# A change to a kernel

A Trainium2 kernel in raw Bass. Each change is traced through the code before it is run; then its result is given, and at the end why.

## The inputs

From the reference program:

~~~python
D_MODEL = 1024
BATCH = 1
SEQ = 512
DEPTH = 1
DEC_BATCH = 1
DEC_SEQ = 1024
PAST_LEN = 128
A_WIDTH = D_MODEL
A_GROUPS = 8
A_GROUP_CH = A_WIDTH // A_GROUPS
CHUNK = 128
HEAD_DIM = 128
N_Q_HEADS = D_MODEL // HEAD_DIM
N_KV_HEADS = 2
WINDOW = 128
BLOCK = 128
ROPE_THETA = 10000.0
Q_W = N_Q_HEADS * HEAD_DIM
KV_W = N_KV_HEADS * HEAD_DIM
IN_W = 2 * A_WIDTH + Q_W + 2 * KV_W + 2 * D_MODEL
SPLITS = (A_WIDTH, 2 * A_WIDTH, 2 * A_WIDTH + Q_W, 2 * A_WIDTH + Q_W + KV_W,
          2 * A_WIDTH + Q_W + 2 * KV_W, 2 * A_WIDTH + Q_W + 2 * KV_W + D_MODEL)
N_GROUPS = 4
EXPERTS_PER_GROUP = 8
N_EXPERTS = N_GROUPS * EXPERTS_PER_GROUP
TOP_K = 2
D_EXPERT = 512
MOE_BLOCK = 128
EPS = 1e-6
NEG = -1e30
kernel_name = "hybrid_sgmlp_swa_hmoe_encoder"
_drawn_inputs = setup_inputs
def setup_inputs(seed: int = 0) -> dict:
    key = jax.random.key(seed)
    ks = jax.random.split(key, 24)
    f32 = jnp.float32
    L = DEPTH
    def nrm(k, shape, scale):
        return jax.random.normal(k, shape, f32) * scale
    def gain(k, shape):
        return 1.0 + 0.01 * jax.random.normal(k, shape, f32)
    return {
        "x_prompt": nrm(ks[0], (BATCH, SEQ, D_MODEL), 1.0),
        "x_sample": nrm(ks[1], (DEC_BATCH, DEC_SEQ, D_MODEL), 1.0),
        "norm_mix_g": gain(ks[2], (L, D_MODEL)),
        "w_in": nrm(ks[3], (L, D_MODEL, IN_W), D_MODEL ** -0.5),
        "norm_v_g": gain(ks[4], (L, A_WIDTH)),
        "w_spatial": nrm(ks[5], (L, A_GROUPS, CHUNK, CHUNK), CHUNK ** -0.5),
        "b_spatial": 1.0 + nrm(ks[6], (L, A_GROUPS, CHUNK), 0.02),
        "q_norm_g": gain(ks[7], (L, HEAD_DIM)),
        "k_norm_g": gain(ks[8], (L, HEAD_DIM)),
        "sink": nrm(ks[9], (L, N_Q_HEADS), 0.5),
        "w_proj_a": nrm(ks[10], (L, A_WIDTH, D_MODEL), A_WIDTH ** -0.5),
        "w_proj_b": nrm(ks[11], (L, Q_W, D_MODEL), Q_W ** -0.5),
        "w_out": nrm(ks[12], (L, D_MODEL, D_MODEL), D_MODEL ** -0.5),
        "norm_ffn_g": gain(ks[13], (L, D_MODEL)),
        "w_router_group": nrm(ks[14], (L, D_MODEL, N_GROUPS), D_MODEL ** -0.5),
        "b_router_group": nrm(ks[15], (L, N_GROUPS), 0.01),
        "w_router_expert": nrm(ks[16], (L, D_MODEL, N_EXPERTS), D_MODEL ** -0.5),
        "b_router_expert": nrm(ks[17], (L, N_EXPERTS), 0.01),
        "w_gate_e": nrm(ks[18], (L, N_EXPERTS, D_MODEL, D_EXPERT), D_MODEL ** -0.5),
        "w_up_e": nrm(ks[19], (L, N_EXPERTS, D_MODEL, D_EXPERT), D_MODEL ** -0.5),
        "w_down_e": nrm(ks[20], (L, N_EXPERTS, D_EXPERT, D_MODEL), D_EXPERT ** -0.5),
    }
def setup_inputs(seed=0):
    import zlib
    import numpy as np
    out = dict(_drawn_inputs(seed))
    spreads = {}
    factors = {'norm_mix_g': 2.896,
     'norm_v_g': 4.546,
     'b_spatial': 3.83,
     'q_norm_g': 8.0,
     'k_norm_g': 8.0,
     'sink': 8.0,
     'norm_ffn_g': 2.959,
     'b_router_group': 26.302,
     'b_router_expert': 3.642}
    for name, (base, spread) in spreads.items():
        noise = np.random.default_rng([zlib.crc32(name.encode()), seed]).standard_normal(out[name].shape)
        drawn = base * np.exp(spread * noise) if base else spread * noise
        out[name] = __import__('jax').numpy.asarray(drawn.astype(out[name].dtype))
    for name, factor in factors.items():
        out[name] = (out[name] * factor).astype(out[name].dtype)
    return out
~~~

## The kernel

This version passes the check below. Parts that the changes do not touch are left out, as marked.

~~~python
from contextlib import ExitStack
import numpy as np
import concourse.bass as bass
from concourse import mybir
F32 = mybir.dt.float32
F32R = mybir.dt.float32r
I32 = mybir.dt.int32
ALU = mybir.AluOpType
ACT = mybir.ActivationFunctionType
AX_X = mybir.AxisListType.X
P = 128
D = 1024
KT = D // P
HD = 128
NH, NKV = 8, 2
REP = NH // NKV
S_PROMPT, S_SAMPLE = 512, 1024
T = S_PROMPT + S_SAMPLE
G = 512
NG = T // G
GT = G // P
NT = T // P
# ... lines 23 to 31 stand in the diff
U0, V0, Q0, K0, VA0, GA0, GB0 = 0, 1024, 2048, 3072, 3328, 3584, 4608
PANELS = [("w_in", K0, 256), ("w_in", VA0, 256), ("w_in", Q0, 512), ("w_in", Q0 + 512, 512),
          ("w_in", GB0, 512), ("w_in", GB0 + 512, 512), ("w_proj_b", 0, 512), ("w_proj_b", 512, 512),
          ("w_in", V0, 512), ("w_in", V0 + 512, 512), ("w_in", U0, 512), ("w_in", U0 + 512, 512),
          ("w_in", GA0, 512), ("w_in", GA0 + 512, 512), ("w_proj_a", 0, 512), ("w_proj_a", 512, 512),
# ... lines 37 to 41 left out
NRAW = 3
NU = NH * GT
SCALE = float(HD) ** -0.5
def mixers(nc, a):
    with ExitStack() as ctx:
        base = nc.sbuf_base + (-nc.sbuf_base) % 64
        arena = {"at": base}
        def place(name, shape, dt, at=None):
# ... lines 50 to 88 left out
        junk, _ = place("junk", [P, D], F32, T2)
# ... lines 90 to 92 left out
        ident, _ = place("ident", [P, P], F32)
# ... lines 94 to 100 left out
        half, _ = place("half", [P, 8], F32)
# ... lines 102 to 110 left out
        aux = [ctx.enter_context(nc.psum_tensor(f"aux{i}", [P, 512], F32)) for i in range(4)]
        def sem(name):
            return ctx.enter_context(nc.semaphore(name))
        raw_in = [sem(f"raw_in{i}") for i in range(NRAW)]
        w_hi_done, w_split, out_ready = sem("w_hi_done"), sem("w_split"), sem("out_ready")
        const_in, const_set, ws_in, ws_ps, ws_done = sem("const_in"), sem("const_set"), sem("ws_in"), sem("ws_ps"), sem("ws_done")
        x_in, xh_in, table_in, bsp_in, x2_in = sem("x_in"), sem("xh_in"), sem("table_in"), sem("bsp_in"), sem("x2_in")
# ... lines 118 to 131 left out
        x2_done, y_out = sem("x2_done"), sem("y_out")
        pool_step, dve_step, settled = sem("pool_step"), sem("dve_step"), sem("settled")
        def quarter(i):
            p, q = divmod(i % QPG, NQ)
            name, c, n = PANELS[p]
            src = a[name][256 * q:256 * q + 256, c:c + n].rearrange("(k p) c -> p k c", p=P)
            buf = raw[i % NRAW][:, 0:2 * n].rearrange("p (k c) -> p k c", k=2)
            return src, buf, w_hi[p % 2][:, 2 * q:2 * q + 2, 0:n], w_lo[p % 2][:, 2 * q:2 * q + 2, 0:n]
        with nc.Block() as block:
            @block.sync
            def _(sp):
                sp.dma_start(ident, a["ident"]).then_inc(const_in, 16)
                sp.dma_start(g_mix, a["norm_mix_g"]).then_inc(const_in, 16)
                for i in range(NRAW):
                    src, buf, _, _ = quarter(i)
# ... lines 147 to 150 left out
                with sp.Fori(0, NG) as g:
                    for i in range(QPG):
                        sp.wait_ge(w_split, g * QPG + (i + 1))
                        src, buf, _, _ = quarter(i + NRAW)
                        sp.dma_start(buf, src).then_inc(raw_in[(i + NRAW) % NRAW], 16)
                sp.wait_ge(w_split, NG * QPG + 1)
                src, buf, _, _ = quarter(NRAW)
                sp.dma_start(buf, src).then_inc(raw_in[0], 16)
            @block.tensor
            def _(pe):
# ... lines 161 to 173 left out
                def transpose_h(g, k, ahead):
                    bank = take(k % 4, g, hT_done, KT, ahead * KT + k + 1)
                    for t in range(GT):
                        mm = pe.transpose(bank[:, t * P:(t + 1) * P], xn[:, t, k * P:(k + 1) * P], ident)
                    mm.then_inc(hT_ps, 1)
                def transpose_halo(g, ahead):
                    for b in range(2):
                        bank = take(b, g, hx_done, 2, 2 * ahead + b + 1)
                        for k in range(4):
                            c = (4 * b + k) * P
                            mm = pe.transpose(bank[:, k * P:(k + 1) * P], xh[:, c:c + P], ident)
# ... lines 185 to 615 left out
            def _(pool):
# ... lines 617 to 625 left out
                    def link():
                        counted["n"] += 1
                        return g * PER_BODY + (base + counted["n"])
# ... lines 629 to 644 left out
                with pool.Fori(0, NG) as g:
# ... lines 646 to 695 left out
                    for c in range(KT):
# ... lines 697 to 699 left out
                        if c >= 4:
                            pool.wait_ge(tanh_a, g * KT + (c - 3))
                            settle()
                            pool.tensor_scalar(sga[:, c - 4, :], sga[:, c - 4, :], 0.5, 0.5, ALU.mult, ALU.add).then_inc(sga_ready, 1)
                    for c in range(4, KT):
                        pool.wait_ge(tanh_a, g * KT + (c + 1))
                        settle()
                        pool.tensor_scalar(sga[:, c, :], sga[:, c, :], 0.5, 0.5, ALU.mult, ALU.add).then_inc(sga_ready, 1)
                    for c in range(KT):
                        pool.wait_ge(ya_gated, g * KT + (c + 1))
                        pool.tensor_tensor(tmp[c % 2], tmp[c % 2], sgb[:, c, :], ALU.add).then_inc(m_ready, 1)
# ... lines 711 to 713 left out
                    pool.dma_start(x2, a["x_all"][bass.ds(g * G, G), :].rearrange("(t p) d -> p t d", p=P)).then_inc(x2_in, 16)
                    load_group(g + 1, g * G + G, g * G + 2 * G)
                    pool.wait_ge(ssx_ready, g * 5 + 10)
                    rms(rsx[:, 0:5], ssx[:, 0:5], 5, D, link).then_inc(rsx_ready, 1)
                    for t in range(GT):
                        pool.wait_ge(x2_done, g * 8 + (8 + 4 + t + 1))
                        settle()
                        for dst in (a["y"], a["x2s"]):
# ... lines 722 to 747 stand in the diff
        prod = sb("r_prod", [P, NT, NE])
        esel, s8 = sb("r_esel", [P, NT, EPG]), sb("r_s8", [P, NT, EPG])
        oh = [sb(f"r_oh{k}", [P, NT, EPG]) for k in range(2)]
        m = [sb(f"r_m{k}", [P, NT]) for k in range(2)]
        dif, ratio, den = sb("r_dif", [P, NT]), sb("r_ratio", [P, NT]), sb("r_den", [P, NT])
        A = [sb(f"r_A{k}", [P, NT, NE]) for k in range(2)]
# ... lines 754 to 843 stand in the diff
                act.activation(ratio, dif, ACT.Exp).then_inc(ratio_done, 1)
            @block.vector
            def _(dve):
                n = [0]
                def link(ins):
                    n[0] += 1
                    ins.then_inc(step, 1)
                    dve.wait_ge(step, n[0])
                def over(ap, n_):
                    return ap.unsqueeze(2).to_broadcast([P, NT, n_])
                def across(ap):
                    return ap.unsqueeze(1).to_broadcast([P, NT, ap.shape[-1]])
                dve.memset(zero, 0.0).then_inc(zero_set, 1)
                dve.memset(onesr, 1.0)
# ... lines 858 to 870 stand in the diff
                    link(dve.tensor_reduce(top, vals, AX_X, ALU.max))
                    link(dve.tensor_tensor(scratch, vals, over(top, width), ALU.is_equal))
                    link(dve.scalar_tensor_tensor(out=scratch, in0=scratch, scalar=-100.0, in1=across(cst[:, 0, 0:width]),
                                                  op0=ALU.mult, op1=ALU.add))
# ... lines 875 to 877 left out
                dve.tensor_tensor(s4, gl, over(gmax, N_GROUPS), ALU.subtract).then_inc(gsub_ready, 1)
# ... lines 879 to 885 left out
                dve.tensor_tensor(dif, m[1], m[0], ALU.subtract).then_inc(dif_ready, 1)
# ... lines 887 to 891 left out
                dve.sem_inc(A_ready, 1)
                dve.wait_ge(eg_done, 1)
                link(dve.reduce_sum(gsum, eg, AX_X))
                link(dve.reciprocal(gp, gsum))
# ... lines 896 to 964 stand in the diff
        xT = sb("e_xT", [P, KT, P])
        th, hid, hidT = sb("e_th", [P, DE]), sb("e_hid", [P, DE]), sb("e_hidT", [P, DE // P, P])
        yo = sb("e_yo", [P, D])
# ... lines 968 to 976 stand in the diff
        ss_done, rs_done, shifted, pstep, settled = (
            sem("e_ss_done"), sem("e_rs_done"), sem("e_shifted"), sem("e_pstep"), sem("e_settled"))
# ... lines 979 to 1015 stand in the diff
                pe.wait_ge(const_in, 32)
                def turn_x(i):
                    pe.wait_ge(x_in, (i + 1) * 16)
                    for b in range(2):
                        for k in range(4):
                            c = (4 * b + k) * P
                            mm = pe.transpose(ps_x[b][:, k * P:(k + 1) * P], xg[:, c:c + P], ident)
                        mm.then_inc(x_ps, 1)
                def gate_up(i):
                    pe.wait_ge(xT_done, i * 2 + 2)
                    for w, ps, w_in, done in ((wg, ps_g, wg_in, g_ps), (wu, ps_u, wu_in, u_ps)):
                        for k in range(KT):
                            if k % 4 == 0:
                                pe.wait_ge(w_in[k // 4], (i + 1) * 16)
                            mm = pe.matmul(ps[:], xT[:, k, :], w[:, k, :], start=(k == 0), stop=(k == KT - 1))
                            if k % 4 == 3:
                                mm.then_inc(done, 1)
                def down(i):
                    pe.wait_ge(hidT_done, i + 1)
                    for k in range(DE // P):
                        if k % 2 == 0:
                            pe.wait_ge(wd_in[k // 2], (i + 1) * 16)
                        for h in range(2):
                            mm = pe.matmul(ps_y[h][:], hidT[:, k, :], wd[:, k, h * 512:(h + 1) * 512], start=(k == 0),
# ... lines 1040 to 1042 left out
                def turn_hidden(i):
                    pe.wait_ge(hid_done, i + 1)
                    for k in range(DE // P):
                        mm = pe.transpose(ps_h[:, k * P:(k + 1) * P], hid[:, k * P:(k + 1) * P], ident)
# ... lines 1047 to 1085 left out
            def _(dve):
# ... lines 1087 to 1095 left out
                def glu(i):
# ... lines 1097 to 1099 left out
                    dve.wait_ge(u_ps, i * 2 + 2)
                    dve.scalar_tensor_tensor(out=hid, in0=th, scalar=hrs2, in1=ps_u[:], op0=ALU.mult, op1=ALU.mult).then_inc(hid_done, 1)
                def weigh(i):
                    dve.wait_ge(y_ps, i * 2 + 6)
                    dve.wait_ge(shifted, i + 1)
                    for h in range(2):
                        dve.tensor_scalar(yo[:, h * 512:(h + 1) * 512], ps_y[h][:], prv[:, 1:2], None, ALU.mult).then_inc(yo_done, 1)
# ... lines 1107 to 1112 left out
                    weigh(i - 1)
                weigh(n - 1)
            @block.gpsimd
            def _(pool):
# ... lines 1117 to 1131 stand in the diff
                    pool.indirect_dma_start(xg, None, a["x2s"], bass.IndirectOffsetOnAxis(ap=nxt[:, 0:1].bitcast(I32), axis=0)).then_inc(x_in, 16)
                def root(i, link):
                    pool.wait_ge(ss_done, i + 1)
                    pool.sem_inc(settled, 1)
                    pool.tensor_scalar(ms, ss, 1.0 / D, EPS, ALU.mult, ALU.add).then_inc(pstep, 1)
                    pool.wait_ge(pstep, link(1))
                    pool.tensor_tensor(rs, ms, half, ALU.pow).then_inc(pstep, 1)
                    pool.wait_ge(pstep, link(2))
                    pool.sem_inc(settled, 1)
                    pool.tensor_scalar(hrs, rs, 0.5, 1.0, ALU.mult, ALU.mult).then_inc(pstep, 1)
                    pool.wait_ge(pstep, link(3))
                    pool.tensor_tensor(hrs2, hrs, rs, ALU.mult).then_inc(rs_done, 1)
# ... lines 1144 to 1171 stand in the diff
                    pool.wait_ge(yo_done, i * 2 + 2)
                    pool.sem_inc(settled, 1)
# ... lines 1174 to 1180 stand in the diff
                scatter()
                pool.wait_ge(y_out, n * 16 + 16)
_WEIGHTS = ["norm_mix_g", "w_in", "norm_v_g", "w_spatial", "b_spatial", "q_norm_g", "k_norm_g", "sink", "w_proj_a",
            "w_proj_b", "w_out", "norm_ffn_g", "w_router_group", "b_router_group", "w_router_expert",
            "b_router_expert", "w_gate_e", "w_up_e", "w_down_e"]
def tables():
    half = HD // 2
# ... lines 1188 to 1192 left out
    for g in range(NG + 1):
        start = max(g - 1, 0) * G
        length = S_PROMPT if g == 0 else S_SAMPLE
        for t in range(5):
            ang = (start + t * P + np.arange(P)).astype(np.float32)[:, None] * inv[None, :]
            rope[g, :, t, 0], rope[g, :, t, 1] = np.cos(ang), np.sin(ang)
# ... lines 1199 to 1209 stand in the diff
    import concourse.bacc as bacc
    from concourse.bass_utils import run_bass_kernel_spmd
    xp, xs = np.asarray(x_prompt)[0], np.asarray(x_sample)[0]
    w = {name: np.asarray(weights[name])[0] for name in _WEIGHTS}
# ... lines 1214 to 1221 left out
    nc = bacc.Bacc("TRN2", target_bir_lowering=False, num_devices=1, dynamic_dma_scratch_size=4096)
    a = {}
    for name in arrays:
        arrays[name] = np.ascontiguousarray(arrays[name])
# ... lines 1226 to 1237 stand in the diff
~~~

## The check

Each version is built for the chip and then run in the instruction-level simulator with its race detector on. The run must end, and the outputs must be finite and agree with the reference within bounds. A version can fail by a data race, a semaphore race, a deadlock, NaN or inf, wrong values, a read of memory that it has not written, or a refusal by the build. The simulator fills memory that was never written with NaN and refuses most reads of bytes that still belong to an earlier tile. The race detector takes semaphore waits and drains, with what follows from them, as order. Queue order serves between TensorE's matmuls and transposes, except in the row-tile case below; on another engine it does not order a compute instruction's write after an earlier compute instruction's read, whatever the distance. It also counts as data races, when nothing orders them, two engines on one PSUM bank and 32-partition quadrant, reads included; two matmuls from different row tiles of one tiling mode into one bank and quadrant; and two Pool instructions in which different Q7 cores both read or both write the same 16 partitions, the cores being counted from each operand's start partition. A wait on an engine's compute instruction covers its earlier compute instructions. Most reads of SBUF or PSUM bytes last written under another tensor's name are refused, padding included.

## Change 1, to the kernel above

~~~diff
--- before.py
+++ after.py
@@ -23,9 +23,9 @@
 N_GROUPS, EPG = 4, 8
 NE = N_GROUPS * EPG
 DE = 512
-CAP = T
 MAXB = 2 * T // P + NE
 NTAB = MAXB + 8
+TW = 3
 EPS = 1e-6
 NEG = -1e30
 BIG = 3e38
@@ -722,26 +722,28 @@
                             pool.dma_start(dst[bass.ds(g * G + t * P, P), :], x2[:, t, :]).then_inc(y_out, 16)
                     pool.wait_ge(y_out, g * 2 * GT * 16 + 2 * GT * 16)
                 assert counted["n"] == PER_BODY, counted
-def route(nc, a):
+def route(nc, a, held):
     with ExitStack() as ctx:
         def sb(name, shape, dt=F32):
             return ctx.enter_context(nc.sbuf_tensor(name, shape, dt))[...]
         def sem(name):
             return ctx.enter_context(nc.semaphore(name))
+        NR = N_GROUPS + NE
+        NX = NT // 2
         x = sb("r_x", [P, NT, D])
         junk = sb("r_junk", [P, D])
-        h2T = sb("r_h2T", [P, 2, KT, G])
-        w_r = sb("r_w", [P, KT, N_GROUPS + NE])
-        bias = sb("r_bias", [P, N_GROUPS + NE])
+        xT = sb("r_xT", [P, 4, KT, P])
+        w_r = sb("r_w", [P, KT, NR])
+        bias = sb("r_bias", [P, NR])
         g_ffn = sb("r_g", [P, KT])
         ident, upper, ones = sb("r_ident", [P, P]), sb("r_upper", [P, P]), sb("r_ones", [P, P])
-        cst = sb("r_cst", [P, 2, EPG + NE])
-        ids = sb("r_ids", [P, NT], I32)
-        pad = sb("r_pad", [P, CAP * NE // P, 2])
+        cst = sb("r_cst", [P, 2, EPG])
+        row = sb("r_row", [P, P])
+        ids, pad_id = sb("r_ids", [P, NT]), sb("r_pad_id", [P, 1])
         zero = sb("r_zero", [P, D])
-        half = sb("r_half", [P, NT])
+        half = sb("r_half", [P, GT])
         ss, rs = sb("r_ss", [P, NT]), sb("r_rs", [P, NT])
-        logits = sb("r_logits", [P, NT, N_GROUPS + NE])
+        logits = sb("r_logits", [P, NT, NR])
         gmax, gsum, gp = sb("r_gmax", [P, NT]), sb("r_gsum", [P, NT]), sb("r_gp", [P, NT])
         s4, eg, ohg = sb("r_s4", [P, NT, N_GROUPS]), sb("r_eg", [P, NT, N_GROUPS]), sb("r_ohg", [P, NT, N_GROUPS])
         pick = sb("r_pick", [P, NT])
@@ -754,90 +756,112 @@
         Asum = sb("r_Asum", [P, NT, NE])
         cum = sb("r_cum", [P, NT + 1, NE])
         pos = sb("r_pos", [P, NT, NE])
+        gate, value = sb("r_gate", [P, 2, NT]), sb("r_value", [P, 2, NT])
         dest_f, dest = sb("r_dest_f", [P, 2, NT]), sb("r_dest", [P, 2, NT], I32)
-        ent = sb("r_ent", [P, 2, NT, 2])
-        nb_i, nb = sb("r_nb_i", [1, NE], I32), sb("r_nb", [1, NE])
-        pend = sb("r_pend", [1, NE])
-        onesr = sb("r_onesr", [1, NE])
-        bi = sb("r_bi", [1, NTAB])
-        cmp_, cmpe = sb("r_cmp", [1, NTAB, NE]), sb("r_cmpe", [1, NTAB, NE])
-        be, bs, bb = sb("r_be", [1, NTAB]), sb("r_bs", [1, NTAB]), sb("r_bb", [1, NTAB])
-        new = sb("r_new", [1, NTAB])
-        tab = sb("r_tab", [1, 4, NTAB], I32)
+        part_i, blk_i = sb("r_part_i", [P, 2, NT], I32), sb("r_blk_i", [P, 2, NT], I32)
+        part, blk = sb("r_part", [P, 2, NT]), sb("r_blk", [P, 2, NT])
+        in_part = sb("r_in_part", [P, 2 * NT, P])
+        in_blk = sb("r_in_blk", [P, 2 * NT, NTAB])
+        carried = sb("r_carried", [P, 2 * NT, 2, NTAB])
+        nb_i, nb = sb("r_nb_i", [P, NE], I32), sb("r_nb", [P, NE])
+        pend, first = sb("r_pend", [P, NE]), sb("r_first", [P, NE])
+        onesr = sb("r_onesr", [P, NE])
+        before, starts = sb("r_before", [P, NE]), sb("r_starts", [P, NE])
+        be, bs = sb("r_be", [P, 1]), sb("r_bs", [P, 1])
+        tabT = sb("r_tabT", [P, TW], I32)
         bank = [ctx.enter_context(nc.psum_tensor(f"r_ps{i}", [P, 512], F32)) for i in range(8)]
-        const_in, x_in, zero_set, set_done, ids_done, pads_out, slots_set = (
-            sem("r_const_in"), [sem(f"r_x_in{i}") for i in range(NG)], sem("r_zero_set"), sem("r_set_done"),
-            sem("r_ids_done"), sem("r_pads_out"), sem("r_slots_set"))
-        sq_done, rs_done, t_ps, t_done, l_ps, l_done = (
-            sem("r_sq_done"), sem("r_rs_done"), sem("r_t_ps"), sem("r_t_done"), sem("r_l_ps"), sem("r_l_done"))
+        ident_in, const_in, x_in, zero_set, set_done, wr_done, pads_out = (
+            sem("r_ident_in"), sem("r_const_in"), [sem(f"r_x_in{i}") for i in range(NX)], sem("r_zero_set"),
+            sem("r_set_done"), sem("r_wr_done"), sem("r_pads_out"))
+        sq_done, rs_done, x_ps, xT_act, xT_dve, l_ps = (
+            sem("r_sq_done"), sem("r_rs_done"), sem("r_x_ps"), sem("r_xT_act"), sem("r_xT_dve"), sem("r_l_ps"))
         gsub_ready, eg_done, dif_ready, ratio_done, A_ready, rank_ps = (
             sem("r_gsub_ready"), sem("r_eg_done"), sem("r_dif_ready"), sem("r_ratio_done"), sem("r_A_ready"), sem("r_rank_ps"))
-        step, pstep, ent_ready, tab_ready, list_out, tab_out = (
-            sem("r_step"), sem("r_pstep"), sem("r_ent_ready"), sem("r_tab_ready"), sem("r_list_out"), sem("r_tab_out"))
+        step, pstep, half_ready, carried_ready, part_ready, slots_ps, tab_ready, tab_out = (
+            sem("r_step"), sem("r_pstep"), sem("r_half_ready"), sem("r_carried_ready"), sem("r_part_ready"),
+            sem("r_slots_ps"), sem("r_tab_ready"), sem("r_tab_out"))
         with nc.Block() as block:
             @block.sync
             def _(sp):
-                for dst, name in ((ident, "ident"), (g_ffn, "norm_ffn_g"), (upper, "upper")):
-                    sp.dma_start(dst, a[name]).then_inc(const_in, 16)
+                def load_x(i):
+                    sp.dma_start(x[:, 2 * i:2 * i + 2, :],
+                                 a["x2s"][2 * i * P:(2 * i + 2) * P, :].rearrange("(t p) d -> p t d", p=P)).then_inc(x_in[i], 16)
+                sp.dma_start(ident, a["ident"]).then_inc(ident_in, 16)
+                load_x(0)
+                sp.dma_start(g_ffn, a["norm_ffn_g"]).then_inc(const_in, 16)
                 sp.dma_start(w_r[:, :, 0:N_GROUPS], a["w_router_group"].rearrange("(k p) c -> p k c", p=P)).then_inc(const_in, 16)
                 sp.dma_start(w_r[:, :, N_GROUPS:], a["w_router_expert"].rearrange("(k p) c -> p k c", p=P)).then_inc(const_in, 16)
+                load_x(1)
                 sp.dma_start(bias[:, 0:N_GROUPS], a["b_router_group"].to_broadcast([P, N_GROUPS])).then_inc(const_in, 16)
                 sp.dma_start(bias[:, N_GROUPS:], a["b_router_expert"].to_broadcast([P, NE])).then_inc(const_in, 16)
-                sp.dma_start(cst, a["counts"].to_broadcast([P, 2 * (EPG + NE)]).rearrange("p (a b) -> p a b", a=2)).then_inc(const_in, 16)
-                sp.dma_start(bi, a["blocks"]).then_inc(const_in, 16)
-                for r in range(NG):
-                    sp.dma_start(x[:, r * GT:(r + 1) * GT, :],
-                                 a["x2s"][r * G:(r + 1) * G, :].rearrange("(t p) d -> p t d", p=P)).then_inc(x_in[r], 16)
+                for i in range(2, NX):
+                    load_x(i)
+                sp.dma_start(upper, a["upper"]).then_inc(const_in, 16)
+                sp.dma_start(cst, a["counts"].to_broadcast([P, 2 * EPG]).rearrange("p (a b) -> p a b", a=2)).then_inc(const_in, 16)
+                sp.dma_start(row, a["row"].to_broadcast([P, P])).then_inc(const_in, 16)
+                sp.dma_start(ids, a["ids"]).then_inc(const_in, 16)
                 sp.wait_ge(zero_set, 1)
                 for dst in (a["y"], a["x2s"]):
                     sp.dma_start(dst[T:T + P, :], zero).then_inc(pads_out, 16)
                 sp.wait_ge(tab_ready, 1)
-                sp.dma_start(a["table"], tab).then_inc(tab_out, 16)
+                sp.dma_start(a["table"].rearrange("o (n c) -> (o n) c", c=TW), tabT[0:NTAB, :]).then_inc(tab_out, 16)
                 sp.wait_ge(tab_out, 16)
+                sp.dma_start(held["tab"], a["table"]).then_inc(held["tab_in"], 16)
+                sp.wait_ge(held["tab_in"], 16)
+                e = sp.value_load(held["tab"][0:1, 0:1], min_val=0, max_val=NE - 1)
+                for w in ("g", "u", "d"):
+                    load_weights(sp, a, held, w, e, None, None)
                 sp.wait_ge(pads_out, 32)
             @block.tensor
             def _(pe):
-                pe.wait_ge(const_in, 9 * 16)
-                def transposes(r, k):
-                    pe.wait_ge(x_in[r], 16)
-                    n = r * KT + k
-                    if n >= 4:
-                        pe.wait_ge(t_done, n - 3)
-                    for t in range(GT):
-                        mm = pe.transpose(bank[n % 4][:, t * P:(t + 1) * P], x[:, r * GT + t, k * P:(k + 1) * P], ident)
-                    mm.then_inc(t_ps, 1)
-                def products(r):
-                    pe.wait_ge(t_done, (r + 1) * KT)
-                    for t in range(GT):
-                        for k in range(KT):
-                            mm = pe.matmul(bank[4 + r][:, 64 * t:64 * t + N_GROUPS + NE], h2T[:, r % 2, k, t * P:(t + 1) * P],
-                                           w_r[:, k, :], start=(k == 0), stop=(k == KT - 1))
+                def turn(t):
+                    pe.wait_ge(x_in[t // 2], 16)
+                    for b in range(2):
+                        if t >= 2:
+                            pe.wait_ge((xT_act, xT_dve)[b], t - 1)
+                        ps = bank[2 * (t % 2) + b]
+                        for k in range(4):
+                            c = (4 * b + k) * P
+                            mm = pe.transpose(ps[:, k * P:(k + 1) * P], x[:, t, c:c + P], ident)
+                        mm.then_inc(x_ps, 1)
+                def product(t):
+                    for k in range(KT):
+                        if k % 4 == 0:
+                            pe.wait_ge((xT_act, xT_dve)[k // 4], t + 1)
+                        c = 64 * (t % GT)
+                        mm = pe.matmul(bank[4 + t // GT][:, c:c + NR], xT[:, t % 4, k, :], w_r[:, k, :],
+                                       start=(k == 0), stop=(k == KT - 1))
                     mm.then_inc(l_ps, 1)
-                for r in range(NG):
-                    for k in range(KT):
-                        transposes(r, k)
-                    products(r)
+                pe.wait_ge(ident_in, 16)
+                turn(0)
+                pe.wait_ge(wr_done, 1)
+                for t in range(NT):
+                    if t + 1 < NT:
+                        turn(t + 1)
+                    product(t)
                 pe.wait_ge(A_ready, 1)
                 pe.wait_ge(set_done, 1)
+                pe.wait_ge(const_in, 9 * 16)
                 flat = Asum.rearrange("p t e -> p (t e)")
-                pe.matmul(bank[0][:, 0:NT * NE], upper, flat, start=True, stop=True)
                 pe.matmul(bank[1][:, 0:NT * NE], ones, flat, start=True, stop=True).then_inc(rank_ps, 1)
+                pe.matmul(bank[0][:, 0:NT * NE], upper, flat, start=True, stop=True).then_inc(rank_ps, 1)
+                pe.wait_ge(carried_ready, 2)
+                for i in range(2 * NT):
+                    pe.wait_ge(part_ready, i + 1)
+                    mm = pe.matmul(bank[2][:, 0:2 * NTAB], in_part[:, i, :], carried[:, i, :, :].rearrange("p c b -> p (c b)"),
+                                   start=(i == 0), stop=(i == 2 * NT - 1))
+                mm.then_inc(slots_ps, 1)
             @block.scalar
             def _(act):
-                act.wait_ge(const_in, 9 * 16)
-                for r in range(NG):
-                    act.wait_ge(x_in[r], 16)
-                    for k in range(KT):
-                        n = r * KT + k
-                        act.wait_ge(t_ps, n + 1)
-                        if r == 2 and k == 0:
-                            act.wait_ge(l_ps, 1)
-                        act.activation(h2T[:, r % 2, k, :], bank[n % 4][:], ACT.Copy, scale=g_ffn[:, k:k + 1]).then_inc(t_done, 1)
-                        if k % 2:
-                            t = r * GT + k // 2
-                            if t:
-                                act.wait_ge(sq_done, t)
-                            act.activation(junk, x[:, t, :], ACT.Square, accum_out=ss[:, t:t + 1]).then_inc(sq_done, 1)
+                for t in range(NT):
+                    act.wait_ge(x_ps, 2 * t + 1)
+                    if t >= 4:
+                        act.wait_ge(l_ps, t - 3)
+                    act.activation(xT[:, t % 4, 0:4, :], bank[2 * (t % 2)][:].rearrange("p (k q) -> p k q", k=4),
+                                   ACT.Copy).then_inc(xT_act, 1)
+                    if t:
+                        act.wait_ge(sq_done, t)
+                    act.activation(junk, x[:, t, :], ACT.Square, accum_out=ss[:, t:t + 1]).then_inc(sq_done, 1)
                 act.wait_ge(gsub_ready, 1)
                 act.activation(eg, s4, ACT.Exp).then_inc(eg_done, 1)
                 act.wait_ge(dif_ready, 1)
@@ -858,13 +882,22 @@
                 dve.memset(cum[:, 0, :], 0.0)
                 dve.memset(ones, 1.0).then_inc(set_done, 1)
                 dve.wait_ge(set_done, 1)
-                dve.wait_ge(const_in, 9 * 16)
-                dve.wait_ge(rs_done, 1)
+                for t in range(NT):
+                    if t == 1:
+                        dve.wait_ge(const_in, 9 * 16)
+                        dve.tensor_tensor(w_r, w_r, g_ffn.unsqueeze(2).to_broadcast([P, KT, NR]), ALU.mult).then_inc(wr_done, 1)
+                    dve.wait_ge(x_ps, 2 * t + 2)
+                    if t >= 4:
+                        dve.wait_ge(l_ps, t - 3)
+                    dve.tensor_copy(xT[:, t % 4, 4:8, :], bank[2 * (t % 2) + 1][:].rearrange("p (k q) -> p k q", k=4)).then_inc(xT_dve, 1)
+                link(dve.tensor_scalar(pad_id, ids[:, 0:1], float(T), None, ALU.add))
                 for r in range(NG):
-                    dve.wait_ge(l_ps, r + 1)
-                    for t in range(GT):
-                        ins = dve.scalar_tensor_tensor(out=logits[:, r * GT + t, :], in0=bank[4 + r][:, 64 * t:64 * t + N_GROUPS + NE],
-                                                       scalar=rs[:, r * GT + t:r * GT + t + 1], in1=bias, op0=ALU.mult, op1=ALU.add)
+                    dve.wait_ge(rs_done, r + 1)
+                    for i in range(GT):
+                        t = r * GT + i
+                        dve.wait_ge(l_ps, t + 1)
+                        ins = dve.scalar_tensor_tensor(out=logits[:, t, :], in0=bank[4 + r][:, 64 * i:64 * i + NR],
+                                                       scalar=rs[:, t:t + 1], in1=bias, op0=ALU.mult, op1=ALU.add)
                 link(ins)
                 gl, el = logits[:, :, 0:N_GROUPS], logits[:, :, N_GROUPS:]
                 def first_max(vals, width, top, scratch, onehot):
@@ -896,69 +929,75 @@
                 dve.wait_ge(ratio_done, 1)
                 link(dve.tensor_scalar(den, ratio, 1.0, None, ALU.add))
                 link(dve.reciprocal(den, den))
-                link(dve.tensor_tensor(ent[:, 0, :, 1], gp, den, ALU.mult))
-                dve.wait_ge(ids_done, 1)
-                for k in range(2):
-                    dve.tensor_copy(ent[:, k, :, 0].bitcast(I32), ids)
-                link(dve.tensor_tensor(ent[:, 1, :, 1], ent[:, 0, :, 1], ratio, ALU.mult))
+                link(dve.tensor_tensor(gate[:, 0, :], gp, den, ALU.mult))
+                link(dve.tensor_tensor(gate[:, 1, :], gate[:, 0, :], ratio, ALU.mult))
                 dve.wait_ge(rank_ps, 1)
                 for t in range(NT):
                     link(dve.tensor_tensor(cum[:, t + 1, :], bank[1][:, t * NE:(t + 1) * NE], cum[:, t, :], ALU.add))
+                link(dve.tensor_scalar(nb_i, cum[:, NT, :], float(P - 1), None, ALU.add))
+                link(dve.tensor_scalar(nb_i, nb_i, 7, None, ALU.arith_shift_right))
+                link(dve.tensor_copy(nb, nb_i))
+                link(dve.tensor_tensor_scan(pend, onesr, nb, 0.0, ALU.mult, ALU.add))
+                link(dve.tensor_scalar(before, pend, ids[:, 0:1], None, ALU.is_le))
+                link(dve.reduce_sum(be, before, AX_X))
+                link(dve.tensor_tensor(starts, before, pend, ALU.mult))
+                link(dve.tensor_reduce(bs, starts, AX_X, ALU.max))
+                dve.tensor_scalar(tabT[:, 0:1], be, float(NE - 1), None, ALU.min)
+                dve.tensor_tensor(tabT[:, 1:2], bs, ids[:, 0:1], ALU.is_equal)
+                link(dve.tensor_copy(tabT[:, 2:3], pend[:, NE - 1:NE]))
+                dve.sem_inc(tab_ready, 1)
+                link(dve.tensor_tensor(first, pend, nb, ALU.subtract))
+                dve.wait_ge(rank_ps, 2)
                 link(dve.tensor_tensor(pos, bank[0][:, 0:NT * NE].rearrange("p (t e) -> p t e", t=NT), cum[:, 0:NT, :], ALU.add))
-                link(dve.tensor_tensor(pos, pos, across(cst[:, 0, EPG:]), ALU.add))
+                link(dve.scalar_tensor_tensor(out=pos, in0=across(first), scalar=float(P), in1=pos, op0=ALU.mult, op1=ALU.add))
                 for k in range(2):
                     link(dve.tensor_tensor(prod, A[k], pos, ALU.mult))
                     link(dve.reduce_sum(dest_f[:, k, :], prod, AX_X))
-                dve.tensor_copy(dest, dest_f).then_inc(ent_ready, 1)
-                link(dve.tensor_scalar(nb_i, cum[0:1, NT, :], float(P - 1), None, ALU.add))
-                link(dve.tensor_scalar(nb_i, nb_i, 7, None, ALU.arith_shift_right))
-                link(dve.tensor_copy(nb, nb_i))
-                link(dve.tensor_tensor_scan(pend, onesr, nb, 0.0, ALU.mult, ALU.add))
-                link(dve.tensor_tensor(cmp_, pend.unsqueeze(1).to_broadcast([1, NTAB, NE]),
-                                       bi.unsqueeze(2).to_broadcast([1, NTAB, NE]), ALU.is_le))
-                link(dve.reduce_sum(be, cmp_, AX_X))
-                link(dve.tensor_tensor(cmpe, cmp_, pend.unsqueeze(1).to_broadcast([1, NTAB, NE]), ALU.mult))
-                link(dve.tensor_reduce(bs, cmpe, AX_X, ALU.max))
-                link(dve.tensor_scalar(be, be, float(NE - 1), None, ALU.min))
-                link(dve.tensor_tensor(bb, bi, bs, ALU.subtract))
-                link(dve.tensor_tensor(new, bi, bs, ALU.is_equal))
-                link(dve.tensor_scalar(bb, bb, float(P), None, ALU.mult))
-                link(dve.scalar_tensor_tensor(out=bb, in0=be, scalar=float(CAP), in1=bb, op0=ALU.mult, op1=ALU.add))
-                link(dve.tensor_scalar(bb, bb, float(NE * CAP - P), None, ALU.min))
-                dve.tensor_copy(tab[:, 0, :], be)
-                dve.tensor_copy(tab[:, 1, :], bb)
-                dve.tensor_copy(tab[:, 3, :], new)
-                link(dve.tensor_copy(tab[:, 2, :], pend[:, NE - 1:NE].to_broadcast([1, NTAB])))
-                dve.sem_inc(tab_ready, 1)
+                link(dve.tensor_copy(dest, dest_f))
+                dve.tensor_scalar(part_i, dest, P - 1, None, ALU.bitwise_and)
+                link(dve.tensor_scalar(blk_i, dest, 7, None, ALU.arith_shift_right))
+                dve.tensor_copy(blk, blk_i)
+                link(dve.tensor_copy(part, part_i))
+                link(dve.tensor_tensor(value, ids.unsqueeze(1).to_broadcast([P, 2, NT]), part, ALU.subtract))
+                link(dve.tensor_scalar(value, value, float(-T), None, ALU.add))
+                link(dve.tensor_tensor(in_blk, blk.rearrange("p k t -> p (k t)").unsqueeze(2).to_broadcast([P, 2 * NT, NTAB]),
+                                       row[:, 0:NTAB].unsqueeze(1).to_broadcast([P, 2 * NT, NTAB]), ALU.is_equal))
+                for c, what in ((0, value), (1, gate)):
+                    dve.tensor_tensor(carried[:, :, c, :], in_blk,
+                                      what.rearrange("p k t -> p (k t)").unsqueeze(2).to_broadcast([P, 2 * NT, NTAB]),
+                                      ALU.mult).then_inc(carried_ready, 1)
+                for i in range(2 * NT):
+                    dve.tensor_scalar(in_part[:, i, :], row, part.rearrange("p k t -> p (k t)")[:, i:i + 1], None,
+                                      ALU.is_equal).then_inc(part_ready, 1)
+                dve.wait_ge(slots_ps, 1)
+                dve.tensor_scalar(held["slots"][:, :, 0].bitcast(I32), bank[2][:, 0:NTAB], pad_id, None, ALU.add)
+                dve.tensor_copy(held["slots"][:, :, 1], bank[2][:, NTAB:2 * NTAB])
             @block.gpsimd
             def _(pool):
-                pool.memset(half, -0.5)
-                pool.iota(pad[:, :, 0].bitcast(I32), pattern=[[0, CAP * NE // P // P], [1, P]], base=T, channel_multiplier=0)
-                pool.memset(pad[:, :, 1], 0.0)
-                pool.iota(ids, pattern=[[P, NT]], base=0, channel_multiplier=1).then_inc(ids_done, 1)
-                pool.wait_ge(ids_done, 1)
-                pool.dma_start(a["slots"].rearrange("(p c) two -> p c two", p=P), pad).then_inc(slots_set, 16)
-                pool.wait_ge(sq_done, NT)
-                pool.tensor_scalar(rs, ss, 1.0 / D, EPS, ALU.mult, ALU.add).then_inc(pstep, 1)
-                pool.wait_ge(pstep, 1)
-                pool.tensor_tensor(rs, rs, half, ALU.pow).then_inc(rs_done, 1)
-                pool.wait_ge(ent_ready, 1)
-                pool.wait_ge(slots_set, 16)
-                for k in range(2):
-                    for t in range(NT):
-                        pool.indirect_dma_start(a["slots"], bass.IndirectOffsetOnAxis(ap=dest[:, k, t:t + 1], axis=0),
-                                                ent[:, k, t, :], None).then_inc(list_out, 16)
-                pool.wait_ge(list_out, 2 * NT * 16)
-def experts(nc, a):
+                pool.memset(half, -0.5).then_inc(half_ready, 1)
+                pool.wait_ge(half_ready, 1)
+                for r in range(NG):
+                    pool.wait_ge(sq_done, (r + 1) * GT)
+                    tiles = slice(r * GT, (r + 1) * GT)
+                    pool.tensor_scalar(rs[:, tiles], ss[:, tiles], 1.0 / D, EPS, ALU.mult, ALU.add).then_inc(pstep, 1)
+                    pool.wait_ge(pstep, r + 1)
+                    pool.tensor_tensor(rs[:, tiles], rs[:, tiles], half, ALU.pow).then_inc(rs_done, 1)
+def load_weights(sp, a, held, w, e, new, free):
+    dst, name = held["w" + w], {"g": "w_gate_e", "u": "w_up_e", "d": "w_down_e"}[w]
+    k = dst.shape[1] // 2
+    for h in range(2):
+        if free is not None:
+            free(h)
+        src = a[name][bass.ds(e, 1), h * k * P:(h + 1) * k * P, :].rearrange("o (k p) c -> p (o k) c", p=P)
+        sp.dma_start(dst[:, h * k:(h + 1) * k, :], src, cond=new, bounds_check=None).then_inc(held[f"w{w}_in"][h], 16)
+def experts(nc, a, held):
     with ExitStack() as ctx:
         def sb(name, shape, dt=F32):
             return ctx.enter_context(nc.sbuf_tensor(name, shape, dt))[...]
         def sem(name):
             return ctx.enter_context(nc.semaphore(name))
-        wg, wu, wd = sb("e_wg", [P, KT, DE]), sb("e_wu", [P, KT, DE]), sb("e_wd", [P, DE // P, D])
-        tab = sb("e_tab", [1, 4, NTAB], I32)
+        wg, wu, wd, tab, slots = (held[name] for name in ("wg", "wu", "wd", "tab", "slots"))
         ident, g_ffn, half = sb("e_ident", [P, P]), sb("e_g", [P, KT]), sb("e_half", [P, 1])
-        ring = sb("e_ring", [P, 4, 2])
         nxt, prv = sb("e_nxt", [P, 2]), sb("e_prv", [P, 2])
         xg, junk = sb("e_xg", [P, D]), sb("e_junk", [P, D])
         ss, ms, rs, hrs, hrs2 = (sb(f"e_{n}", [P, 1]) for n in ("ss", "ms", "rs", "hrs", "hrs2"))
@@ -968,9 +1007,8 @@
         ps_g, ps_u, ps_h = (ctx.enter_context(nc.psum_tensor(f"e_ps{n}", [P, 512], F32)) for n in "guh")
         ps_x = [ctx.enter_context(nc.psum_tensor(f"e_psx{i}", [P, 512], F32)) for i in range(2)]
         ps_y = [ctx.enter_context(nc.psum_tensor(f"e_psy{i}", [P, 512], F32)) for i in range(2)]
-        tab_in, const_in, set_done = sem("e_tab_in"), sem("e_const_in"), sem("e_set_done")
-        wg_in, wu_in, wd_in = ([sem(f"e_{n}_in{h}") for h in range(2)] for n in ("wg", "wu", "wd"))
-        slots_in, x_in, y_out = sem("e_slots_in"), sem("e_x_in"), sem("e_y_out")
+        tab_in, wg_in, wu_in, wd_in = (held[name] for name in ("tab_in", "wg_in", "wu_in", "wd_in"))
+        const_in, set_done, x_in, y_out = sem("e_const_in"), sem("e_set_done"), sem("e_x_in"), sem("e_y_out")
         g_ps, u_ps, x_ps, y_ps, h_ps = sem("e_g_ps"), sem("e_u_ps"), sem("e_x_ps"), sem("e_y_ps"), sem("e_h_ps")
         xT_done, tanh_done, glu_done, hid_done, hidT_done, yo_done = (
             sem("e_xT_done"), sem("e_tanh_done"), sem("e_glu_done"), sem("e_hid_done"), sem("e_hidT_done"), sem("e_yo_done"))
@@ -979,37 +1017,30 @@
         with nc.Block() as block:
             def blocks(eng):
                 eng.wait_ge(tab_in, 16)
-                return eng.value_load(tab[0:1, 2, 0:1], min_val=2 * T // P, max_val=MAXB)
+                return eng.value_load(tab[0:1, 2:3], min_val=2 * T // P, max_val=MAXB)
             @block.sync
             def _(sp):
-                reads = {"w_gate_e": g_ps, "w_up_e": u_ps, "w_down_e": y_ps}
-                sp.dma_start(tab, a["table"]).then_inc(tab_in, 16)
+                reads = {"g": g_ps, "u": u_ps, "d": y_ps}
                 sp.dma_start(ident, a["ident"]).then_inc(const_in, 16)
                 sp.dma_start(g_ffn, a["norm_ffn_g"]).then_inc(const_in, 16)
                 n = blocks(sp)
-                def load(i, dst, name, w_in):
-                    e = sp.value_load(tab[0:1, 0, bass.ds(i, 1)], min_val=0, max_val=NE - 1)
-                    new = sp.value_load(tab[0:1, 3, bass.ds(i, 1)], min_val=0, max_val=1)
-                    k = dst.shape[1] // 2
-                    for h in range(2):
-                        if not isinstance(i, int):
-                            sp.wait_ge(reads[name], i * 2 + (h + (3 if name == "w_down_e" else -1)))
+                def load(i, w):
+                    e = sp.value_load(tab[0:1, bass.ds(i * TW, 1)], min_val=0, max_val=NE - 1)
+                    new = sp.value_load(tab[0:1, bass.ds(i * TW + 1, 1)], min_val=0, max_val=1)
+                    def free(h):
+                        if isinstance(i, int):
+                            sp.wait_ge(reads[w], i * 2 + h - 1)
+                        else:
+                            sp.wait_ge(reads[w], i * 2 + (h + (3 if w == "d" else -1)))
                             sp.sem_inc(settled, 1)
-                        elif i:
-                            sp.wait_ge(reads[name], i * 2 + h - 1)
-                        src = a[name][bass.ds(e, 1), h * k * P:(h + 1) * k * P, :].rearrange("o (k p) c -> p (o k) c", p=P)
-                        sp.dma_start(dst[:, h * k:(h + 1) * k, :], src, cond=None if isinstance(i, int) and not i else new,
-                                     bounds_check=None).then_inc(w_in[h], 16)
-                load(0, wg, "w_gate_e", wg_in)
-                load(0, wu, "w_up_e", wu_in)
-                load(0, wd, "w_down_e", wd_in)
-                load(1, wg, "w_gate_e", wg_in)
-                load(1, wu, "w_up_e", wu_in)
+                    load_weights(sp, a, held, w, e, new, free)
+                load(1, "g")
+                load(1, "u")
                 with sp.Fori(1, n - 1) as i:
-                    load(i + 1, wg, "w_gate_e", wg_in)
-                    load(i + 1, wu, "w_up_e", wu_in)
-                    load(i, wd, "w_down_e", wd_in)
-                load(n - 1, wd, "w_down_e", wd_in)
+                    load(i + 1, "g")
+                    load(i + 1, "u")
+                    load(i, "d")
+                load(n - 1, "d")
             @block.tensor
             def _(pe):
                 n = blocks(pe)
@@ -1117,15 +1148,9 @@
                 pool.memset(half, -0.5).then_inc(set_done, 1)
                 n = blocks(pool)
                 pool.wait_ge(set_done, 1)
-                def load_slots(i):
-                    first = pool.value_load(tab[0:1, 1, bass.ds(i, 1)], min_val=0, max_val=NE * CAP - P)
-                    pool.dma_start(ring[:, i % 4, :] if isinstance(i, int) else ring[:, bass.ds(i % 4, 1), :],
-                                   a["slots"][bass.ds(first, P), :]).then_inc(slots_in, 16)
                 def entry(i):
-                    return ring[:, i % 4, :] if isinstance(i, int) else ring[:, bass.ds(i % 4, 1), :].rearrange("p o c -> p (o c)")
+                    return slots[:, i, :] if isinstance(i, int) else slots[:, bass.ds(i, 1), :].rearrange("p o c -> p (o c)")
                 def gather(i, copied):
-                    pool.wait_ge(slots_in, i * 16 + 16)
-                    pool.sem_inc(settled, 1)
                     pool.tensor_copy(nxt, entry(i)).then_inc(pstep, 1)
                     pool.wait_ge(pstep, copied)
                     pool.sem_inc(settled, 1)
@@ -1144,28 +1169,25 @@
                 def scatter():
                     pool.indirect_dma_start(a["y"], bass.IndirectOffsetOnAxis(ap=prv[:, 0:1].bitcast(I32), axis=0), yo, None,
                                             compute_op=ALU.add).then_inc(y_out, 16)
-                load_slots(0)
-                pool.iota(prv[:, 0:1].bitcast(I32), pattern=[[0, 1]], base=T, channel_multiplier=1)
+                gather(0, 1)
+                pool.tensor_copy(prv, entry(NTAB - 1))
                 pool.memset(yo, 0.0).then_inc(pstep, 1)
-                pool.wait_ge(pstep, 1)
+                pool.wait_ge(pstep, 2)
                 scatter()
-                gather(0, 2)
-                load_slots(1)
                 root(0, lambda k: 2 + k)
                 pool.wait_ge(x_ps, 2)
                 pool.wait_ge(x_in, 16)
                 gather(1, 6)
-                load_slots(2)
                 pool.wait_ge(hid_done, 1)
                 root(1, lambda k: 6 + k)
                 with pool.Fori(1, n) as i:
                     pool.wait_ge(x_ps, i * 2 + 2)
                     pool.wait_ge(x_in, i * 16 + 16)
+                    pool.sem_inc(settled, 1)
                     gather(i + 1, i * 4 + 6)
-                    load_slots(i + 2)
                     pool.wait_ge(y_out, i * 16)
                     pool.sem_inc(settled, 1)
-                    pool.tensor_copy(prv, entry(i + 3)).then_inc(shifted, 1)
+                    pool.tensor_copy(prv, entry(i - 1)).then_inc(shifted, 1)
                     pool.wait_ge(hid_done, i + 1)
                     root(i + 1, lambda k: i * 4 + (6 + k))
                     pool.wait_ge(shifted, i)
@@ -1174,7 +1196,7 @@
                     scatter()
                 pool.wait_ge(y_out, n * 16)
                 pool.sem_inc(settled, 1)
-                pool.tensor_copy(prv, entry(n + 3)).then_inc(shifted, 1)
+                pool.tensor_copy(prv, entry(n - 1)).then_inc(shifted, 1)
                 pool.wait_ge(shifted, n)
                 pool.wait_ge(yo_done, n * 2 + 2)
                 pool.sem_inc(settled, 1)
@@ -1199,11 +1221,9 @@
         for m, block in enumerate((0, 1, GT - 1)):
             pos = start + block * P + k
             mask[g, :, m] = np.where(band & (pos >= 0) & (pos < length), 0.0, NEG)
-    counts = np.zeros((2, EPG + NE), np.float32)
-    counts[0, :EPG] = np.arange(EPG)
-    counts[1, :EPG] = np.arange(EPG) - 100
-    counts[0, EPG:] = np.arange(NE) * CAP
-    return {"counts": counts.reshape(1, -1), "blocks": np.arange(NTAB, dtype=np.float32)[None, :],
+    counts = np.stack([np.arange(EPG), np.arange(EPG) - 100]).astype(np.float32)
+    return {"counts": counts.reshape(1, -1), "row": np.arange(P, dtype=np.float32)[None, :],
+            "ids": np.ascontiguousarray(np.arange(T, dtype=np.float32).reshape(NT, P).T),
             "upper": np.triu(np.ones((P, P), np.float32), 1), "ident": np.eye(P, dtype=np.float32), "rope": rope.reshape((NG + 1) * P, -1),
             "mask": mask.reshape((NG + 1) * P, -1)}
 def kernel(x_prompt, x_sample, **weights):
@@ -1226,12 +1246,19 @@
         a[name] = nc.dram_tensor(name, arrays[name].shape, mybir.dt.from_np(arrays[name].dtype), kind="ExternalInput").ap()
     a["y"] = nc.dram_tensor("y", (T + P, D), F32, kind="ExternalOutput").ap()
     a["x2s"] = nc.dram_tensor("x2s", (T + P, D), F32, kind="Internal").ap()
-    a["slots"] = nc.dram_tensor("slots", (NE * CAP, 2), F32, kind="Internal").ap()
-    a["table"] = nc.dram_tensor("table", (1, 4, NTAB), I32, kind="Internal").ap()
+    a["table"] = nc.dram_tensor("table", (1, NTAB * TW), I32, kind="Internal").ap()
     build(nc, a)
     y = run_bass_kernel_spmd(nc, [arrays], core_ids=[0]).results[0]["y"]
     return y[None, :S_PROMPT], y[None, S_PROMPT:T]
 def build(nc, a):
     mixers(nc, a)
-    route(nc, a)
-    experts(nc, a)
+    with ExitStack() as ctx:
+        held = {}
+        for name, shape, dt in (("wg", [P, KT, DE], F32), ("wu", [P, KT, DE], F32), ("wd", [P, DE // P, D], F32),
+                                ("slots", [P, NTAB, 2], F32), ("tab", [1, NTAB * TW], I32)):
+            held[name] = ctx.enter_context(nc.sbuf_tensor(name, shape, dt))[...]
+        held["tab_in"] = ctx.enter_context(nc.semaphore("tab_in"))
+        for w in ("wg", "wu", "wd"):
+            held[w + "_in"] = [ctx.enter_context(nc.semaphore(f"{w}_in{h}")) for h in range(2)]
+        route(nc, a, held)
+        experts(nc, a, held)
~~~

### Trace

1. Hunks in order.
- Constants: `CAP` goes, `TW = 3` comes; NTAB stays 24+32+8 = 64.
- `route` storage: `xT` [P,4,8,P], `row`, float `ids`, `pad_id`, `gate`, `value`, `in_part`, `in_blk`, `carried`, `tabT`; per-pair `x_in`, new semaphores.
- `route` sync: reordered loads, table through `tabT`, then `held["tab"]` and the weights of block 0's expert.
- `route` tensor: `turn`/`product` per tile over banks 0-3 and 4-6; rank matmuls into banks 1 and 0; slot matmuls into bank 2.
- `route` scalar and vector: the copy out of PSUM is split between them; `w_r` is scaled in place; `logits` is read per tile.
- `route` vector tail: table on all partitions, slots by one-hot matmul.
- `route` Pool: `rs` per group of four tiles.
- `experts`: `held` buffers, ring removed, entries read from `slots`.
- Host tables and `build`: `row`, `ids`, held allocations.

2. Space per partition. Held: 3 x 16 KiB + 512 + 768 bytes, about 49 KiB. `route`: x 48 KiB, xT 16, in_part 12, carried 12, in_blk 6, junk and zero 8, the rest near 19. The total is near 170 KiB against about 208 KiB usable in the Trainium skill's "SBUF — State Buffer" page. Enough room.

3. Loads. `const_in` gets g_ffn, two w_r, two bias, upper, cst, row, ids: nine, matching `9 * 16`. None of them waits. DVE at t=1 waits for all nine, multiplies `w_r` in place and raises `wr_done`; PE waits `wr_done, 1` before product(0). PE does turn(0) first, and DVE t=0 needs only `x_ps` 2, so there is no cycle.

4. Transpose banks 0-3. turn(2) writes banks 0 and 1 after `xT_act`/`xT_dve` >= 1, which are the copies of tile 0. turn(11) waits for 10, tile 9's copies, in banks 2 and 3. Slot t%4 of xT: the copy of tile 4 waits `l_ps` >= 1 (product 0), that of tile 11 waits for 8 (product 7, slot 3). Both halves are guarded on both writers. turn(4) precedes product(3) and needs only tile 2's copies, so the pipeline moves.

5. Product banks: `bank[4 + t // GT][:, c:c + NR]` with c = 64*(t%4). Tiles 0-3 use bank 4, 4-7 bank 5, 8-11 bank 6. Each `start` clears bits over the bank, but earlier groups there are complete, so their data stays. Values are right.

6. Does the DVE read these banks while PE writes them? The read is `dve.wait_ge(l_ps, t + 1)` followed by `in0=bank[4 + r][:, 64 * i:64 * i + NR]`. DVE reaches it after all twelve xT copies. Copy 11 waited `l_ps` >= 8, so products 0-7 are complete and banks 4 and 5 are quiet for r=0 and r=1. For r=2, i=0: t=8, the wait is `l_ps` >= 9, product 8 complete. Products 9, 10 and 11 also write bank 6, all 128 partitions, hence the same quadrants.

7. Could another wait cover products 9-11? `rs_done` >= 3 needs Pool, which needs `sq_done` >= 12, which needs ACT's square of tile 11. ACT's own latest wait on PE products is `l_ps` >= 8 at t=11; its `x_ps` >= 23 covers turn(11)'s first half. DVE's `x_ps` >= 24 covers turn(11), which PE issues before product(10). In PE order, turn(11) comes after product(9), so `x_ps` >= 24 covers product 9. Products 10 and 11 follow turn(11) and are covered by nothing before the read of t=8. In the other direction, product(11) waits `xT_dve` >= 12 and `xT_act` >= 12; those order it after the copies, not after or before the logits read. The first uncovered pair is therefore DVE's read of tile 8's columns in bank 6 against product(10) and product(11); tile 9's read has the same pair, and tile 10's read against product 11 remains.
The Trainium skill's "PSUM — Partial Sum Buffer" page says disjoint columns of one bank and quadrant still collide, reads included. The old code waited `l_ps, r + 1`, one increment per whole bank. Time may keep them apart (square, two Pool instructions), but no semaphore does.

8. Rank matmuls: PE waits `A_ready`, set after the logits on DVE. Bank 1 is written with `rank_ps` 1, bank 0 with 2. DVE reads bank 1 after 1 while PE writes bank 0: distinct banks. Bank 0 is read after `rank_ps` 2. Bank 2 is written after `carried_ready` 2, then read after `slots_ps` 1.

9. Slot values. dest = first*128 + rank; part = dest & 127, blk = dest >> 7. The matmul at (m, b) sums token - part - 1536 for the one pair with part = m, and adding `pad_id` = m + 1536 gives the token. An empty slot gives 1536 + m with gate 0. In the token column the magnitudes are small integers, and each slot receives at most one nonzero term. The linked steps cover `part`, `value`, `in_blk`, `gate`; `carried` and `in_part` increment per instruction and PE waits 24 `part_ready`.

10. Table. Row b: be = count of pend <= b, bs = largest such pend, new = (bs == b), count = pend[31]. The last `link` covers the two writes before it, then `tab_ready`. `tabT[0:64]` goes to DRAM, `tab_out` is waited, then `held["tab"]` is loaded and `tab_in` waited before `value_load`. The weights of block 0's expert go in unconditionally, and `experts` continues with load(1, ...) for g and u, with the same free counts as before.

11. `experts` Pool. gather(0,1) raises `pstep` to 1, memset to 2, root(0) waits 3, 4, 5, gather(1,6) waits 6, root(1) waits 7-9, loop i=1 gather waits 10: counts agree. Entry n <= 56 and entry 63 (padding) lie inside 64. `entry(i - 1)` equals the former `(i + 3) % 4` position. `slots` is written by DVE's last two instructions in `route` without an increment; the read comes in the next `nc.Block`. How the block's end orders them is not printed, so it carries no finding.

12. Weighing: arithmetic, counts and space close. One fault stands: DVE's per-tile reads of bank 6 beside products 10 and 11 of the same bank, ordered by no semaphore. A detector that works from waits should report it in `route`, before any output is compared. The forecast is a PSUM bank race; the reservation is whether the detector flags the pair when the run's timing separates them.

Verdict before the run: it fails with a data race (chance of passing: 22 in 100).

### Result

The version failed with a data race.

~~~text
PsumBankConflict: PSUM bank conflict (core 0): DVE READ(r_ps6) and the earlier PE WRITE(r_ps6) both use PSUM bank 6, partitions 0-31, and nothing orders them: the earlier instruction is PE instruction #6581 and engine DVE is only synchronized with PE instructions through #6566.
Prior Instruction I-6495 :  PE Matmult out=[dt.float32@r_ps6_set+192:[[512, 128], [1, 36]]] in=[dt.float32@r_w_set+216:[[288, 128], [1, 36]], dt.float32@r_xT_set+3840:[[4096, 128], [1, 128]]] start_tensor_calc=False stop_tensor_calc=False tile_size=(128, 128) tile_position=(0, 0) 
Current Instruction I-6675 : DVE TensorScalarPtr wait:S[r_l_ps]>=9 out=[dt.float32@r_logits_set+288:[[432, 128], [1, 36]]] in=[dt.float32@r_ps6_set:[[512, 128], [1, 36]], dt.float32@r_rs_set+8:[[12, 128], [1, 1]], dt.float32@r_bias_set:[[36, 128], [1, 36]]] op0=AluOpType.mult reverse0=False op1=AluOpType.add reverse1=False apply_transpose=False is_tensor_scalar_addr=False is_scalar_tensor_tensor=True is_tensor_tensor_scan=False negate_second_output=False 
~~~

## Trying a fix

Step 7 found this pair. The DVE read writing `logits` at +288 is tile 8, waiting `l_ps` >= 9; PE #6581 writes `r_ps6` +192 from xT +3840, product(11) with k=6. DVE's order through #6566 stops at turn(11), before products 10 and 11.

~~~diff
--- before.py
+++ after.py
@@ -894,7 +894,7 @@
                 for r in range(NG):
                     dve.wait_ge(rs_done, r + 1)
+                    dve.wait_ge(l_ps, (r + 1) * GT)
                     for i in range(GT):
                         t = r * GT + i
-                        dve.wait_ge(l_ps, t + 1)
                         ins = dve.scalar_tensor_tensor(out=logits[:, t, :], in0=bank[4 + r][:, 64 * i:64 * i + NR],
                                                        scalar=rs[:, t:t + 1], in1=bias, op0=ALU.mult, op1=ALU.add)
~~~

One wait per group, for 4, 8 or 12 products, puts every write to a bank before its first logits read. Products 8-11 need only the xT copies, which DVE issues earlier, so no cycle arises and no count or space changes. The remaining risk lies behind the first fault: the one-hot slot matmul, the integer shifts and masks, the handover of `held` across the two blocks, and the conditional weight loads. Chance of passing: 80 in 100.

The patched version passed the check.

The run confirms that the whole-bank wait settles the pair and that none of the forecast's remaining risks fails the check; it was not run on a chip. The patch cures the fault, giving up the per-tile reads of bank 6 beside later products. Banks 4 and 5 were already covered, so no other place needs mending. "which DVE issues earlier" fits half of the xT copies: chunks 0-3 are ScalarE's, also independent of the logits reads.

## Why change 1 failed

The checker's stated rule decides, and the Trainium skill's "PSUM — Partial Sum Buffer" page agrees: two engines on one bank and quadrant need an order, disjoint columns and reads included. The earlier kernel raised `l_ps` once per bank and waited `r + 1`.

On a chip an overlap would raise `PSUM_COLLISION` and corrupt the read. `rs_done` 3 makes DVE wait for tile 11's square and Pool's two instructions, so a real overlap may be rare; not run.

The trace in hindsight. Steps 6 and 7 decided it, and they hold. Recounted and agreeing: nine `const_in` loads, the `l_ps` waits in the copies, the `pstep` values, and entry n at most 56 below 64. Step 11 left open how the block's end orders the write of `slots` before its read; the patched version keeps those lines, so the check accepts them. Step 12's reservation about timing is settled too: the checker reported the pair as unordered.

To carry over. When a semaphore goes from one increment per PSUM bank to one per column group, check that each reader on another engine is ordered against every TensorE write to that bank and quadrant, not only those to its own columns: either the reader waits for the write, as in the patch, or the later write waits for the read.
